# A change to a kernel

A Trainium2 kernel in raw Bass. Each change is traced through the code before it is run; then its result is given, and at the end why.

## The inputs

From the reference program:

~~~python
D_MODEL = 1024
BATCH = 1
SEQ = 512
DEPTH = 2
DEC_BATCH = 8
DEC_SEQ = 8
PAST_LEN = 256
PAGE_SIZE = 128
POOL_WIDTH = D_MODEL // 4
POOL_WINDOWS = (2, 4, 8, 16)
POOL_GROUP_W = POOL_WIDTH // len(POOL_WINDOWS)
POOL_KEEP = max(POOL_WINDOWS) - 1
GMLP_WIDTH = D_MODEL // 4
GMLP_GROUPS = 4
GMLP_GROUP_W = GMLP_WIDTH // GMLP_GROUPS
CHUNK = 128
N_HEADS = 8
HEAD_DIM = 64
N_KV_HEADS = 2
GQA = N_HEADS // N_KV_HEADS
NSA_WIDTH = N_HEADS * HEAD_DIM
ROT_DIM = HEAD_DIM // 4
ROPE_THETA = 500000.0
CMP_LEN = 32
CMP_STRIDE = 16
CMP_HIDDEN = 2 * HEAD_DIM
SEL_LEN = 64
SEL_TOPN = 16
WINDOW = 512
Q_BLOCK = 128
N_EXPERTS = 16
N_EXPERT_GROUPS = 4
EXPERTS_PER_GROUP = N_EXPERTS // N_EXPERT_GROUPS
TOP_K = 2
D_EXPERT = D_MODEL // 4
DN_ALPHA = (2 * DEPTH) ** 0.25
DN_BETA = (8 * DEPTH) ** -0.25
LN_EPS = 1e-5
NEG_INF = -1e30
FORCE = 1e9
IN_SPLITS = (POOL_WIDTH, GMLP_WIDTH, GMLP_WIDTH, NSA_WIDTH, 6 * N_KV_HEADS * HEAD_DIM, 3 * N_HEADS, 3 * D_MODEL)
~~~

The reference program's inputs, by name, type and shape:

~~~text
x_prompt: float32 [1, 512, 1024]
x_sample: float32 [8, 8, 1024]
cache_cmp_kv: float32 [2, 20, 128, 2, 2, 64]
cache_sel_kv: float32 [2, 20, 128, 2, 2, 64]
state_win_kv: float32 [2, 8, 256, 2, 2, 64]
state_pool: float32 [2, 8, 15, 256]
page_table: int32 [8, 2]
w_in: float32 [2, 1024, 5144]
pool_w: float32 [2, 4, 64, 64]
pool_scale: float32 [2, 256]
gmlp_ln_g: float32 [2, 256]
gmlp_ln_b: float32 [2, 256]
gmlp_ws: float32 [2, 4, 128, 128]
gmlp_bs: float32 [2, 4, 128]
cmp_pe: float32 [2, 2, 32, 64]
cmp_w1: float32 [2, 2, 2048, 128]
cmp_b1: float32 [2, 2, 128]
cmp_w2: float32 [2, 2, 128, 64]
w_branch_pool: float32 [2, 256, 1024]
w_branch_gmlp: float32 [2, 256, 1024]
w_branch_nsa: float32 [2, 512, 1024]
w_out: float32 [2, 1024, 1024]
ln1_g: float32 [2, 1024]
ln1_b: float32 [2, 1024]
ln2_g: float32 [2, 1024]
ln2_b: float32 [2, 1024]
w_router: float32 [1024, 16]
b_router: float32 [16]
w_gate: float32 [2, 16, 1024, 256]
w_up: float32 [2, 16, 1024, 256]
w_down: float32 [2, 16, 256, 1024]
~~~

## The kernel

This version passes the check below. Parts that the changes do not touch are left out, as marked.

~~~python
from contextlib import ExitStack
import numpy as np
import concourse.bass as bass
from concourse import mybir
F32 = mybir.dt.float32
F32R = mybir.dt.float32r
I32 = mybir.dt.int32
ALU = mybir.AluOpType
ACT = mybir.ActivationFunctionType
AX = mybir.AxisListType
D, SEQ, L = 1024, 512, 2
B, TS, PAST, PAGE = 8, 8, 256, 128
NS = B * TS
TOK = SEQ + NS
KT_D = D // 128
NT = SEQ // 128
TILES = [128] * NT + [NS]
# ... lines 18 to 20 left out
HD, NH, NKV, GQA = 64, 8, 2, 4
# ... lines 22 to 31 left out
XC = SEQ + B * PAST + CL
HC = XC // 2
NG = XC // CS
NB = NG - 2
# ... lines 36 to 41 left out
for _n, _w in [("ident", 128), ("diag", 128), ("cos", NTT * 8), ("sin", NTT * 8), ("cm", NT * 32), ("cneg", NT * 32),
               ("newneg", 2 * 64), ("scneg", 2 * 128), ("bcur0", 4 * 128), ("bcur", 4 * 128), ("bprev", 4 * 128),
               ("bst", 4 * 64), ("bnew", 4 * 64), ("tri", 128), ("ones", 128), ("e16", 16), ("g4", 4), ("th", 5),
               ("chunk", 32), ("gm", 128), ("gms", 64), ("blk", 4), ("rowhead", 4), ("mhalf", NTT), ("gsel", 256), ("lane", 128), ("tok", NTT)]:
# ... lines 46 to 50 left out
for _n, _w in [("w2", 128), ("poolw", 256), ("wsT", 512), ("bsT", 256), ("pscale", 2), ("b1", 2), ("wss", 32),
# ... lines 52 to 55 left out
def constants():
# ... lines 57 to 67 left out
    pos[NT, :NS] = PAST + r[:NS] % TS
# ... lines 69 to 109 left out
    put("rowhead", (r % 32 // 8)[:, None] == np.arange(4)[None])
    put("mhalf", np.full((128, NTT), -0.5))
    put("lane", np.tile(r, (128, 1)))
    put("tok", np.minimum(np.arange(NTT)[None] * 128 + r[:, None], TOK - 1))
# ... lines 114 to 117 left out
    put("gsel", gs)
# ... lines 119 to 132 left out
def build(nc, io):
    with ExitStack() as ctx:
# ... lines 135 to 147 left out
        k.xT, k.xT_low = two_types(nc, ctx, "xT", [128, KT_D, TOK])
        k.oT, k.oT_low = two_types(nc, ctx, "oT", [128, KT_D, TOK])
# ... lines 150 to 154 left out
        k.ps = ctx.enter_context(nc.psum_tensor("ps", [128, 8, 512], F32))
# ... lines 156 to 164 left out
        with nc.Fori(0, L) as layer:
            k.layer = layer
            with ExitStack() as phase:
# ... lines 168 to 170 left out
                k.uT = sp("uT", [128, 2, TOK])
                k.vn = sp("vn", [128, NTT, 256])
                k.qT = sp("qT", [128, GQA, SEQ])
                k.qsT = sp("qsT", [128, NKV, B, GQA, TS])
                k.KT = sp("KT", [128, 2, NKV, SEQ])
                k.KTs = sp("KT_sample", [128, 2, NS])
                k.kcT = sp("kcT", [128, NKV, 32])
                k.kcsT = sp("kcT_sample", [128, NB - 32])
                k.vblk = sp("vblk", [128, NKV, GQA, HD])
                k.vcs = sp("vcs", [128, NKV, HD])
                k.gates = sp("gates", [128, NTT, 24])
                k.gsr = sp("gates_by_row", [128, 2, NKV, 3])
                with ExitStack() as early:
                    def se(name, shape, dt=F32):
                        return early.enter_context(nc.sbuf_tensor(name, shape, dt))
                    k.XT = se("XT", [128, NKV, 2, HC])
# ... lines 187 to 198 left out
def prologue(k, first_in):
    nc, io = k.nc, k.io
    with nc.Block() as block:
        @block.sync
        def _(sp):
# ... lines 204 to 208 left out
            sp.dma_start(k.x[0:NS, NT, :], io["xs"]).then_inc(k.x_in, 16)
# ... lines 210 to 213 left out
def project(k):
    nc, io, l, ps = k.nc, k.io, k.layer, k.ps
# ... lines 216 to 227 left out
    with ExitStack() as ctx:
# ... lines 229 to 241 left out
        TH = TOK // 2
# ... lines 243 to 249 left out
        def _(sp):
            for u in range(NU):
# ... lines 252 to 257 left out
                if u == RING:
                    sp.dma_start(k.const[:, :], io["consts"]).then_inc(k.const_in, 16)
                    for j in range(B * PAST // PAGE):
                        page = sp.value_load(k.pt[0:1, j:j + 1], min_val=0, max_val=N_POOL - 1)
                        at = (SEQ + j * PAGE) // 2
                        sp.dma_start(k.XT[:, :, :, at:at + PAGE // 2], io["cmp_pages"][l, page]).then_inc(k.pages_in, 16)
                if u == RING + 2:
                    for h in range(NKV):
# ... lines 266 to 271 left out
            for c, (op, os) in enumerate([("o_cmp_p", "o_cmp_s"), ("o_sel_p", "o_sel_s"), ("o_win_p", None)]):
                cols = slice(KV0 + 256 * c, KV0 + 256 * (c + 1))
                sp.dma_start(io[op][l].rearrange("(i p) c -> p i c", p=128), k.z[:, 0:NT, cols]).then_inc(k.stored, 16)
                if os:
                    sp.dma_start(io[os][l], k.z[0:NS, NT, cols]).then_inc(k.stored, 16)
# ... lines 277 to 286 left out
            sp.dma_start(io["o_gmlp_s"][l], k.vn[0:NS, NT, :]).then_inc(k.stored, 16)
        @block.gpsimd
        def _(pool):
            pool.memset(k.z[64:128, NT, :], 0.0).then_inc(z_cleared, 1)
            pool.wait_ge(z_cleared, 1)
            for h in range(NKV):
                other = slice((1 - h) * HD, (2 - h) * HD)
                k.pool.after(pool.memset(k.KT[other, :, h, :], 0.0))
                k.pool.after(pool.memset(k.kcT[other, h, :], 0.0))
# ... lines 296 to 307 left out
        def _(pe):
# ... lines 309 to 343 left out
            for u in range(4 + 4):
                if u == 4:
                    pe.wait_ge(roped, 2)
                for i in range(NT):
# ... lines 348 to 351 left out
                    for h in range(NKV):
                        col = KV0 + 128 * (u - 6) + HD * h
                        for odd in range(2):
                            last = pe.matmul(ps[odd * HD:(odd + 1) * HD, u, h * 256 + i * 64:h * 256 + (i + 1) * 64],
                                             k.z[:, i, col:col + HD], k.ident[:, odd:128:2], start=True, stop=True)
                last.then_inc(t_done, 1)
            pe.wait_ge(t_out, 2)
            for u in range(4):
                src = k.z[0:NS, NT, Q0 + u * 128:Q0 + (u + 1) * 128]
                last = pe.transpose(ps[:, 0, u * NS:(u + 1) * NS], src, k.ident[0:NS, 0:NS])
            last.then_inc(t_done, 1)
            for u in range(2):
                col = KV0 + 256 * (u + 1)
                last = pe.transpose(ps[:, 1, u * NS:(u + 1) * NS], k.z[0:NS, NT, col:col + 128], k.ident[0:NS, 0:NS])
            last.then_inc(t_done, 1)
        @block.scalar
        def _(act):
# ... lines 369 to 397 left out
            act.activation(k.gates[:, :, :], k.z[:, :, G0:G0 + 24], ACT.Tanh, scale=0.5).then_inc(gate_tanh, 1)
            for u in range(8):
                act.wait_ge(t_done, u + 1)
                if u < 4:
                    act.activation(k.qT[:, u, :], ps[:, u, :], ACT.Copy, scale=HD ** -0.5).then_inc(t_out, 1)
                elif u < 6:
                    for h in range(NKV):
                        hs = slice(h * HD, (h + 1) * HD)
                        last = act.copy(k.KT[hs, u - 4, h, :], ps[hs, u, :])
                    last.then_inc(t_out, 1)
                else:
                    act.copy(k.XT[:, :, u - 6, 0:SEQ // 2], ps[:, u, :].rearrange("p (h t) -> p h t", h=2)).then_inc(t_out, 1)
            act.wait_ge(t_done, 9)
            for h in range(NKV):
                hs = slice(h * HD, (h + 1) * HD)
                for i in range(GQA):
                    act.activation(k.qsT[hs, h, :, i, :], ps[hs, 0, i * NS:(i + 1) * NS].rearrange("p (b t) -> p b t", b=B),
                                   ACT.Copy, scale=HD ** -0.5)
            act.wait_ge(t_done, 10)
            act.copy(k.KTs[:, :, :], ps[:, 1, 0:2 * NS].rearrange("p (u t) -> p u t", u=2))
        @block.vector
        def _(dve):
            def rope(base, n, step):
                def half(o):
                    return k.z[:, :, base:base + n * HD].rearrange("p i (h d) -> p i h d", d=HD)[:, :, :, o:o + 8]
                cos = k.c["cos"].rearrange("p (i d) -> p i d", i=NTT).unsqueeze(2).broadcast_to([128, NTT, n, 8])
                sin = k.c["sin"].rearrange("p (i d) -> p i d", i=NTT).unsqueeze(2).broadcast_to([128, NTT, n, 8])
                t = [rt[:, a, 0:NTT * n * 8].rearrange("p (i h d) -> p i h d", i=NTT, h=n) for a in range(4)]
                dve.tensor_tensor(t[0], half(0), cos, ALU.mult)
                dve.tensor_tensor(t[1], half(8), sin, ALU.mult)
                dve.tensor_tensor(t[2], half(8), cos, ALU.mult)
                k.dve.after(dve.tensor_tensor(t[3], half(0), sin, ALU.mult))
                dve.tensor_tensor(half(0), t[0], t[1], ALU.subtract)
                return dve.tensor_tensor(half(8), t[2], t[3], ALU.add)
            def rest(low, src, high):
                return dve.tensor_tensor(low, src, high.bitcast(F32), ALU.subtract)
            def x_low(q):
                ks = slice(2 * q, 2 * q + 2)
                dve.wait_ge(x_hi, q + 1)
                rest(k.xT_low[:, ks, :], k.xT[:, ks, :], xh[:, ks, :]).then_inc(x_lo, 1)
            def w_low(u):
                dve.wait_ge(w_hi, u + 1)
                rest(wl[:, u % RING, 0:width[u]], w32[:, u % RING, 0:width[u]],
                     wh[:, u % HRING, 0:width[u]]).then_inc(w_lo, 1)
            x_low(0)
            w_low(0)
            x_low(1)
            w_low(1)
            x_low(2)
            x_low(3)
            for u in range(2, NU):
                w_low(u)
                if u == 10:
                    dve.wait_ge(k.const_in, 16)
                    dve.wait_ge(z_out, FIRST[2])
                    rope(Q0, NH, HD).then_inc(roped, 1)
                    dve.wait_ge(roped, 1)
                if u == 14:
                    dve.wait_ge(z_out, FIRST[3])
                    for c in range(3):
                        last = rope(KV0 + 256 * c, NKV, HD)
                        if c < 2:
                            k.dve.after(last)
                    last.then_inc(roped, 1)
            dve.wait_ge(z_out, NRES)
            for i in range(NTT):
                last = dve.bn_stats(st[:, i, :], k.z[:, i, V0:V0 + 256])
            k.dve.after(last)
            for i in range(NTT):
                last = dve.bn_aggr(mv[:, i, :], st[:, i, :])
            last.then_inc(stat_ready, 1)
            dve.wait_ge(rstd_ready, 1)
            for i in range(NTT):
                last = dve.tensor_scalar(k.vn[:, i, :], k.z[:, i, V0:V0 + 256], mv[:, i, 0:1], rs[:, i:i + 1],
                                         ALU.subtract, ALU.mult)
            k.dve.after(last)
            dve.wait_ge(small_in, 32)
            k.dve.after(dve.tensor_tensor(k.vn[:, :, :], k.vn[:, :, :],
                                          k.s["vg"].unsqueeze(1).broadcast_to([128, NTT, 256]), ALU.mult))
            dve.tensor_tensor(k.vn[:, :, :], k.vn[:, :, :],
                              k.s["vb"].unsqueeze(1).broadcast_to([128, NTT, 256]), ALU.add).then_inc(vn_ready, 1)
            dve.wait_ge(gate_tanh, 1)
            dve.tensor_scalar(k.gates[:, :, :], k.gates[:, :, :], 0.5, 0.5, ALU.mult, ALU.add)
def mixers(k):
    nc, io, l, ps, c = k.nc, k.io, k.layer, k.ps, k.c
    sem = k.sem
    w1_in, masked = sem("w1_in"), sem("gmlp_masked")
    d_done, d_out, mix_done, mix_out, y_done = (sem("pool_d_done"), sem("pool_d_out"), sem("mix_done"),
                                                sem("mix_out"), sem("pool_y_done"))
    u_done, u1_out, x_ready, th_ready, hid_ready = (sem("cmp_u_done"), sem("cmp_u1_out"), sem("cmp_x_ready"),
                                                    sem("cmp_tanh_ready"), sem("cmp_hid_ready"))
    gr_done, kc_done = sem("gate_rows_done"), sem("kc_done")
    with ExitStack() as ctx:
        def sb(name, shape):
            return ctx.enter_context(nc.sbuf_tensor(name, shape, F32))
        w1 = sb("w1", [128, 2, CS, HID])
        dT = k.oT[:, 0:2, :]
        wmT = sb("wmT", [128, 4, 128])
        wmsT = sb("wmsT", [128, 4, NS])
        u1 = sb("u1", [128, 4, UW])
        bias = sb("cmp_bias", [128, 4])
        spare = k.oT[:, 4:8, :].rearrange("p a t -> p (a t)")
        xh, th, hid = (spare[:, n * 4 * NB:(n + 1) * 4 * NB].rearrange("p (n m) -> p n m", n=4) for n in range(3))
# ... lines 501 to 507 stand in the diff
        @block.tensor
        def _(pe):
            for g in range(4):
                p, half = g // 2, slice(64 * (g % 2), 64 * (g % 2) + 64)
                col = slice(A0 + 64 * g, A0 + 64 * g + 64)
                for i in range(NT):
                    out = ps[half, p, i * 128:(i + 1) * 128]
                    cur = c["bcur0" if i == 0 else "bcur"][:, g * 128:(g + 1) * 128]
                    pe.matmul(out, k.z[:, i, col], cur, start=True, stop=(i == 0))
                    if i:
                        pe.matmul(out, k.z[:, i - 1, col], c["bprev"][:, g * 128:(g + 1) * 128], start=False, stop=True)
                out = ps[half, 2, p * 64:p * 64 + 64]
                pe.matmul(out, k.spool[0:B * KEEP, 64 * g:64 * g + 64], c["bst"][0:B * KEEP, g * 64:g * 64 + 64],
                          start=True, stop=False)
                last = pe.matmul(out, k.z[0:NS, NT, col], c["bnew"][0:NS, g * 64:g * 64 + 64], start=False, stop=True)
            last.then_inc(d_done, 1)
            pe.wait_ge(masked, 1)
            for g in range(4):
                p, half = g // 2, slice(64 * (g % 2), 64 * (g % 2) + 64)
                for i in range(NT):
                    pe.matmul(ps[half, 3 + p, i * 128:(i + 1) * 128], k.vn[:, i, 64 * g:64 * g + 64], wmT[:, g, :],
                              start=True, stop=True)
                last = pe.matmul(ps[half, 5, p * 64:p * 64 + 64], k.vn[0:NS, NT, 64 * g:64 * g + 64],
# ... lines 531 to 546 stand in the diff
                for a in range(2):
                    for j in range(CS // 2):
                        last = pe.matmul(ps[:, BANK[kv][a], 0:2 * UW].rearrange("p (h m) -> p h m", h=2),
# ... lines 550 to 558 stand in the diff
                          k.s["w2"][:, 64:128], start=True, stop=True)
                last = pe.matmul(ps[:, 7, 128 + h * HD:192 + h * HD], hid[:, 2 + h, 32:NB], k.s["w2"][:, 64:128],
                                 start=True, stop=True)
            last.then_inc(kc_done, 1)
        @block.scalar
        def _(act):
            for kv in range(2):
                act.wait_ge(u_done, kv + 1)
                act.copy(u1[:, 2 * kv:2 * kv + 2, :], ps[:, BANK[kv][1], 0:2 * UW].rearrange("p (h m) -> p h m", h=2)
                         ).then_inc(u1_out, 1)
            act.wait_ge(x_ready, 1)
            act.activation(th[:, :, :], hid[:, :, :], ACT.Tanh, scale=0.7978845608028654).then_inc(th_ready, 1)
# ... lines 571 to 578 stand in the diff
            s = k.s
            dve.tensor_tensor(wmT[:, :, :], s["wsT"].rearrange("p (g t) -> p g t", g=4),
                              c["gm"].unsqueeze(1).broadcast_to([128, 4, 128]), ALU.mult)
            dve.tensor_tensor(wmsT[0:NS, :, :].rearrange("p g (b t) -> p g b t", b=B),
                              s["wss"][0:NS].rearrange("p (g t) -> p g t", g=4).unsqueeze(2).broadcast_to([NS, 4, B, TS]),
                              c["gms"][0:NS].rearrange("p (b t) -> p b t", b=B).unsqueeze(1).broadcast_to([NS, 4, B, TS]),
                              ALU.mult).then_inc(masked, 1)
            dve.tensor_copy(k.mk[:, 0:128], k.ident)
            dve.tensor_copy(k.mk[:, 128:256], c["diag"])
            dve.tensor_copy(k.mk[:, 256:512], c["scneg"])
            dve.tensor_copy(k.mk[:, 512:640], c["newneg"])
            dve.wait_ge(d_done, 1)
            dve.tensor_copy(dT[:, :, 0:SEQ], ps[:, 0:2, :])
            dve.tensor_copy(dT[:, :, SEQ:TOK], ps[:, 2, 0:128].rearrange("p (a t) -> p a t", a=2)).then_inc(d_out, 1)
            dve.wait_ge(mix_done, 1)
            bs = s["bsT"].rearrange("p (a t) -> p a t", a=2)
            for p in range(2):
                dve.tensor_tensor(k.oT[:, 2 + p, 0:SEQ].rearrange("p (i t) -> p i t", i=NT),
                                  ps[:, 3 + p, :].rearrange("p (i t) -> p i t", i=NT),
                                  bs[:, p, :].unsqueeze(1).broadcast_to([128, NT, 128]), ALU.add)
            for p in range(2):
                last = dve.tensor_tensor(k.oT[:, 2 + p, SEQ:TOK].rearrange("p (b t) -> p b t", b=B),
                                         ps[:, 5, 64 * p:64 * p + 64].rearrange("p (b t) -> p b t", b=B),
                                         bs[:, p, 0:TS].unsqueeze(1).broadcast_to([128, B, TS]), ALU.add)
# ... lines 603 to 622 stand in the diff
                U = ps[:, BANK[kv][0], h * UW:(h + 1) * UW]
                step(dve.scalar_tensor_tensor(bias[:, n:n + 1], U[:, NB:NB + 1], s["b1"][:, kv:kv + 1],
                                              u1[:, n, NB + 1:NB + 2], ALU.add, ALU.add))
                last = dve.scalar_tensor_tensor(xh[:, n, :], U[:, 0:NB], bias[:, n:n + 1], u1[:, n, 1:NB + 1],
                                                ALU.add, ALU.add)
            step(last)
            step(dve.tensor_tensor(th[:, :, :], xh[:, :, :], xh[:, :, :], ALU.mult))
            step(dve.tensor_scalar(th[:, :, :], th[:, :, :], 0.044715, 1.0, ALU.mult, ALU.add))
            dve.tensor_tensor(hid[:, :, :], th[:, :, :], xh[:, :, :], ALU.mult).then_inc(x_ready, 1)
            dve.wait_ge(th_ready, 1)
# ... lines 633 to 638 stand in the diff
                dve.scalar_tensor_tensor(k.vblk[:, h, :, :],
                                         ps[:, 7, h * HD:(h + 1) * HD].unsqueeze(1).broadcast_to([128, 4, HD]), 0.5,
                                         c["blk"].unsqueeze(2).broadcast_to([128, 4, HD]), ALU.mult, ALU.mult)
def attention(k):
    nc, io, l, ps, c = k.nc, k.io, k.layer, k.ps, k.c
    sem = k.sem
    LAG_T, LAG_V = 2, 3
    units = []
    for t in range(NT):
        units += [("kv", t, kvh, i, br) for kvh in range(NKV) for i in range(GQA) for br in range(2)]
        units.append(("cmp", t, 0, 0, 0))
    for g in range(2):
        for kvh in range(NKV):
            units.append(("scmp", g, kvh, 0, 0))
            units += [("skv", g, kvh, 0, br) for br in range(2)]
    NU = len(units)
    group = [u[1] + (NT if u[0][0] == "s" else 0) for u in units]
    scored = [n for n in range(NU) if units[n][0] != "cmp"]
    order = {n: m for m, n in enumerate(scored)}
    last_of = [max(n for n in range(NU) if group[n] == gr) for gr in range(NT + 2)]
    def on_act(n):
        return n % 2 == 1
    def copied(eng, n):
        if on_act(n):
            eng.wait_ge(pt_by_act, len([m for m in range(n + 1) if on_act(m)]))
        else:
            eng.wait_ge(pt_by_dve, len([m for m in range(n + 1) if not on_act(m)]))
    sel_in, win_in = sem("sel_pages_in"), sem("win_rows_in")
    k.rows_cleared = sem("expert_rows_cleared")
    s_done, masked, p_ready = sem("score_done"), sem("score_masked"), sem("prob_ready")
    cs_done, cs_taken, cs_ready, cp_exp, cp_ready = (sem("cmp_score_done"), sem("cmp_score_taken"), sem("cmp_score_ready"),
                                                     sem("cmp_exp_done"), sem("cmp_prob_ready"))
    weighed = sem("branches_weighed")
    pt_done, pt_by_act, pt_by_dve, av_done = sem("pt_done"), sem("pt_by_act"), sem("pt_by_dve"), sem("av_done")
    o_out, ot_done = sem("o_out"), sem("ot_done")
    with ExitStack() as ctx:
        def sb(name, shape):
            return ctx.enter_context(nc.sbuf_tensor(name, shape, F32))
        sel = sb("sel_pages", [128, B, 2, 256])
        win = sb("win_rows", [128, B, 2, 256])
        P = sb("probs", [128, 3, 512])
        PT = sb("probsT", [128, 2, 512])
        cp = sb("cmp_probs", [128, NT, NH, 32])
        cpf = cp[:, :, :, :].rearrange("p t h c -> p t (h c)")
        mx = sb("row_max", [128, 3])
        mxc = sb("cmp_max", [128, NT, NH])
        cden = sb("cmp_den", [128, NT, NH])
        den = sb("den", [128, 2, 3, 8])
        wgt = sb("wgt", [128, 2, 3, 8])
        acc = sb("acc", [128, 3, 512])
        otm = sb("otm", [128, NT, 512])
        osm = sb("osm", [128, 2, 128])
        block = ctx.enter_context(nc.Block())
        past = (sel, win)
        def vcol(br, kvh):
            return slice(KV0 + 256 * (br + 1) + 128 + kvh * HD, KV0 + 256 * (br + 1) + 128 + (kvh + 1) * HD)
        @block.sync
        def _(sp):
            for j in range(B * PAST // PAGE):
                page = sp.value_load(k.pt[0:1, j:j + 1], min_val=0, max_val=N_POOL - 1)
                sp.dma_start(sel[:, j // 2, j % 2, :], io["sel_pages"][l, page]).then_inc(sel_in, 16)
            sp.dma_start(win[:, :, :, :], io["win_rows"][l]).then_inc(win_in, 16)
            with sp.Fori(0, l * (MAXCH // 2 - 1) + 1):
                sp.sem_inc(k.rows_cleared, 16)
            with sp.Fori(l * (MAXCH // 2 - 1), MAXCH // 2) as p:
                sp.dma_start(io["ys"][bass.ds(p * 256, 256), :].rearrange("(p c) (q e) -> p (c q) e", p=128, e=256),
                             k.zrow[:, :].unsqueeze(1).broadcast_to([128, 8, 256])).then_inc(k.rows_cleared, 16)
        @block.tensor
        def _(pe):
            def scores(n):
                kind, t, kvh, i, br = units[n]
                if kind == "cmp":
                    return
                m = order[n]
                bank = m % 3
                if m >= 3:
                    pe.wait_ge(p_ready, m - 2)
                lo, hi, mcol = {"kv": (t * 128, (t + 1) * 128, 128), "scmp": (0, 128, 256 + 128 * t),
                             "skv": (256, 320, 512 + 64 * t)}[kind]
                pe.matmul(ps[:, bank, lo:hi], k.mk[:, 0:128], k.mk[:, mcol:mcol + hi - lo], start=True,
# ... lines 719 to 723 left out
                elif kind == "scmp":
                    q = k.qsT[:, kvh, 4 * t:4 * t + 4, :, :].rearrange("p b i t -> p (b i t)")
                    last = pe.matmul(ps[:, bank, 0:128], q, k.kcsT[:, :], start=False, stop=True,
# ... lines 727 to 754 left out
            def values(n):
# ... lines 756 to 762 left out
                if kind == "cmp":
                    for h in range(NKV):
                        last = pe.matmul(ps[:, 5, h * 256:(h + 1) * 256], pt[:, h * 128:(h + 1) * 128],
                                         k.vblk[:, h, :, :].rearrange("p i d -> p (i d)"), start=True, stop=True)
                elif kind == "kv":
                    out = ps[:, 6 + br, (kvh * 4 + i) * HD:(kvh * 4 + i + 1) * HD]
# ... lines 769 to 771 left out
                elif kind == "scmp":
                    last = pe.matmul(ps[:, 5, kvh * HD:(kvh + 1) * HD], pt[:, 0:128], k.vcs[:, kvh, :],
                                     start=True, stop=True)
                else:
                    pe.matmul(ps[:, 6 + br, kvh * HD:(kvh + 1) * HD], pt[0:NS, 256:384], k.z[0:NS, NT, vcol(br, kvh)],
                              start=True, stop=False, skip_group_check=True)
                    for b in range(4):
                        for a in range(2):
                            last = pe.matmul(ps[32 * b:32 * b + 32, 6 + br, kvh * HD:(kvh + 1) * HD],
                                             pt[:, a * 128 + 32 * b:a * 128 + 32 * b + 32],
                                             past[br][:, 4 * t + b, a, 128 + kvh * HD:128 + (kvh + 1) * HD],
                                             start=False, stop=(a == 1), skip_group_check=True)
                last.then_inc(av_done, 1)
            for t in range(NT):
                out = ps[:, 6 + t // 2, t % 2 * 256:t % 2 * 256 + 256].rearrange("p (h i c) -> p i h c", h=NKV, i=GQA)
                for i in range(GQA):
                    last = pe.matmul(out[:, i, :, :], k.qT[:, i, t * 128:(t + 1) * 128], k.kcT[:, :, :],
# ... lines 789 to 805 left out
        def copy_probs(eng, copy, n, done):
# ... lines 807 to 812 left out
            if kind == "skv":
                last = copy(PT[0:NS, n % 2, 256:384], ps[0:NS, 3 + n % 2, 256:384])
            last.then_inc(done, 1)
        @block.gpsimd
        def _(pool):
            for gr in range(NT + 2):
                n = (NH if gr < NT else NKV) * HD
# ... lines 820 to 830 left out
        def _(act):
            def probs(n):
# ... lines 833 to 845 left out
                act.activation(P[:, m % 3, 0:w], ps[:, m % 3, 0:w], ACT.Exp, bias=mx[:, m % 3:m % 3 + 1],
# ... lines 847 to 855 left out
            for i in range(GQA):
                act.wait_ge(ot_done, i + 1)
                act.copy(k.oT[:, 4 + i, 0:SEQ], ps[:, i, :])
        @block.vector
        def _(dve):
            step = k.dve.after
            def cmp_softmax(n):
                neg = c["cneg"].rearrange("p (t c) -> p t c", t=NT).unsqueeze(2).broadcast_to([128, NT, NH, 32])
                ok = c["cm"].rearrange("p (t c) -> p t c", t=NT).unsqueeze(2).broadcast_to([128, NT, NH, 32])
# ... lines 865 to 868 left out
                if n == 1:
                    dve.wait_ge(cs_taken, 1)
                    step(dve.tensor_reduce(mxc[:, :, :], cp[:, :, :, :], AX.X, ALU.max))
                    dve.tensor_tensor(cp[:, :, :, :], cp[:, :, :, :], mxc[:, :, :].unsqueeze(3).broadcast_to([128, NT, NH, 32]),
# ... lines 873 to 876 left out
                if n == 7:
                    dve.wait_ge(cp_ready, 1)
                    step(dve.tensor_reduce(cden[:, :, :], cp[:, :, :, :], AX.X, ALU.add))
            def mask(n):
# ... lines 881 to 888 left out
                dve.tensor_reduce(mx[:, m % 3:m % 3 + 1], ps[:, m % 3, 0:w], AX.X, ALU.max, negate=True).then_inc(masked, 1)
            def shapes(gr):
                return (NH, k.gates[:, gr, :].rearrange("p (h c) -> p c h", c=3)) if gr < NT else \
                       (NKV, k.gsr[:, gr - NT, :, :].rearrange("p h c -> p c h"))
            def weights(gr):
                n, gates = shapes(gr)
# ... lines 895 to 901 left out
                step(dve.tensor_tensor(w, w, gates, ALU.mult))
            def weigh(gr):
# ... lines 904 to 907 left out
                for b in range(3):
                    dve.tensor_tensor(acc[:, b, 0:n * HD].rearrange("p (h d) -> p h d", d=HD),
                                      ps[:, 5 + b, 0:n * HD].rearrange("p (h d) -> p h d", d=HD),
                                      wgt[:, gr % 2, b, 0:n].unsqueeze(2).broadcast_to([128, n, HD]), ALU.mult
# ... lines 912 to 925 left out
            for i in range(GQA):
                dve.tensor_copy(k.oT[:, 4 + i, SEQ:TOK].rearrange("p (b t) -> p b t", b=B), src[:, :, i, :])
class Norm:
# ... lines 929 to 948 left out
    def load(self, eng):
        src = self.k.io["ln"][self.k.layer, self.row:self.row + 2, :].unsqueeze(0).broadcast_to([128, 2, D])
# ... lines 951 to 966 left out
    def normalise(self, act, i):
# ... lines 968 to 970 left out
        act.activation(x, x, ACT.Identity, scale=self.rs[0:rows, i:i + 1], bias=self.nb[0:rows, i:i + 1]
                       ).then_inc(self.normed, 1)
    def scale(self, dve, i):
# ... lines 974 to 1005 left out
def merge(k):
    nc, io, l, ps = k.nc, k.io, k.layer, k.ps
# ... lines 1008 to 1016 left out
    with ExitStack() as ctx:
# ... lines 1018 to 1021 left out
        xh = sb("xT_high", [128, KT_D, TOK], F32R)
        oh = sb("oT_high", [128, KT_D, TOK], F32R)
        mT, ml = two_types(nc, ctx, "mergedT", [128, KT_D, TOK])
        mh = sb("mergedT_high", [128, KT_D, TOK], F32R)
        tg = sb("tanh_gate", [128, 2, TOK])
        part = sb("branch_part", [128, TOK])
        wo32 = k.oT[:, :, 0:HALF]
# ... lines 1029 to 1033 left out
        TH = TOK // 2
        HALVES = (slice(0, TH), slice(TH, TOK))
# ... lines 1036 to 1124 left out
        def _(act):
            def x_high(n):
                what, lo, hi = X_PARTS[n]
                src, dst = (k.xT, xh) if what == "x" else (k.oT, oh)
# ... lines 1129 to 1144 left out
            for u in range(NG_):
# ... lines 1146 to 1150 left out
                act.activation(tg[:, u % 2, :].rearrange("p (a t) -> p a t", a=2), ps[:, base:base + 2, 0:TH],
                               ACT.Tanh, scale=0.5).then_inc(g_ready, 1)
# ... lines 1153 to 1166 left out
        def _(dve):
            def rest(low, src, high):
                return dve.tensor_tensor(low, src, high.bitcast(F32), ALU.subtract)
            def x_low(n):
                what, lo, hi = X_PARTS[n]
                low, src, high = (k.xT_low, k.xT, xh) if what == "x" else (k.oT_low, k.oT, oh)
# ... lines 1173 to 1215 left out
            for i in range(NTT + 1):
# ... lines 1217 to 1223 left out
                if i:
                    norm.scale(dve, i - 1)
# ... lines 1226 to 1232 left out
def experts(k):
    nc, io, l, ps, c = k.nc, k.io, k.layer, k.ps, k.c
# ... lines 1235 to 1250 left out
    with ExitStack() as outer:
# ... lines 1252 to 1257 left out
        with ExitStack() as ctx:
# ... lines 1259 to 1263 left out
            both = sb("both", S3)
# ... lines 1265 to 1361 left out
            def _(act):
                act.wait_ge(k.lg_done, NTT)
                act.wait_ge(ex_clear, 1)
                act.activation(ex[:, 0:NT, :], ps[:, LOGITS, 0:NT * E].rearrange("p (i e) -> p i e", i=NT), ACT.Exp, scale=-1.0)
                act.activation(ex[0:NS, NT, :], ps[0:NS, LOGITS, NT * E:NTT * E], ACT.Exp, scale=-1.0).then_inc(ex_ready, 1)
# ... lines 1367 to 1375 left out
                with act.Fori(0, pairs(act)) as p:
                    for a in range(2):
                        act.wait_ge(gu_done, 2 * p + a + 3)
                        act.activation(tgt[a][:, :], ps[:, GB[a], 0:FE], ACT.Tanh, scale=0.5).then_inc(tanh_ready, 1)
# ... lines 1380 to 1420 left out
            def _(dve):
# ... lines 1422 to 1427 left out
                step(dve.tensor_tensor(score[:, :, :], aff[:, :, :], k.br[:, :].unsqueeze(1).broadcast_to(S3), ALU.add))
# ... lines 1429 to 1439 left out
                def first_best(val, out, order, width, tmp):
                    shape = [128, NTT, width]
                    step(dve.tensor_reduce(v[:, 0, :], val, AX.X, ALU.max))
                    step(dve.tensor_tensor(tmp, val, v[:, 0, :].unsqueeze(2).broadcast_to(shape), ALU.is_equal))
                    step(dve.tensor_tensor(tmp, tmp, order.unsqueeze(1).broadcast_to(shape), ALU.mult))
                    step(dve.tensor_reduce(v[:, 1, :], tmp, AX.X, ALU.max))
                    step(dve.tensor_tensor(out, tmp, v[:, 1, :].unsqueeze(2).broadcast_to(shape), ALU.is_equal))
# ... lines 1447 to 1450 left out
                step(dve.tensor_tensor(ms4, s4, G[0].unsqueeze(3).broadcast_to(S4), ALU.mult))
                step(dve.tensor_tensor(ms4, ms4, G[1].unsqueeze(3).broadcast_to(S4), ALU.add))
# ... lines 1453 to 1457 left out
                for a in range(2):
                    step(dve.tensor_tensor(t1[:, :, :], oh[:, a, :, :], aff[:, :, :], ALU.mult))
                    step(dve.tensor_reduce(v[:, a, :], t1[:, :, :], AX.X, ALU.add))
# ... lines 1461 to 1463 left out
                step(dve.tensor_tensor(wt[:, :, :], v[:, 0:2, :], v[:, 2, :].unsqueeze(1).broadcast_to([128, 2, NTT]), ALU.mult))
                dve.wait_ge(rank_done, 1)
                step(dve.tensor_copy(cnt[:, :], ps[:, 1, NTT * E:(NTT + 1) * E]))
                step(dve.tensor_tensor(big[:, 0:5, :], cnt[:, :].unsqueeze(1).broadcast_to([128, 5, E]),
                                       c["th"].unsqueeze(2).broadcast_to([128, 5, E]), ALU.is_gt))
                step(dve.tensor_reduce(nch[:, :], big[:, 0:5, :].rearrange("p m e -> p e m"), AX.X, ALU.add))
# ... lines 1470 to 1472 left out
                step(dve.tensor_copy(t1[:, :, :], basev[:, :].unsqueeze(1).broadcast_to(S3)))
                step(dve.tensor_tensor(t1[:, 0:NT, :], ps[:, 1, 0:NT * E].rearrange("p (i e) -> p i e", i=NT),
                                       t1[:, 0:NT, :], ALU.add))
                step(dve.tensor_tensor(t1[0:NS, NT, :], ps[0:NS, 1, NT * E:NTT * E], t1[0:NS, NT, :], ALU.add))
                for a in range(2):
                    step(dve.tensor_tensor(ms[:, :, :], t1[:, :, :], oh[:, a, :, :], ALU.mult))
                    step(dve.tensor_reduce(slotf[:, a, :], ms[:, :, :], AX.X, ALU.add))
# ... lines 1480 to 1484 left out
                step(dve.tensor_tensor(ge[:, :, :], ln.unsqueeze(2).broadcast_to([128, n2, MAXCH + 3]),
                                       c["chunk"][:, 0:MAXCH + 3].unsqueeze(1).broadcast_to([128, n2, MAXCH + 3]), ALU.is_ge))
                step(dve.tensor_reduce(ln, ge[:, :, 1:MAXCH + 3], AX.X, ALU.add))
                step(dve.scalar_tensor_tensor(ln, ln, -128.0, s2, ALU.mult, ALU.add))
                dve.tensor_tensor(R[:, :, :], ln.unsqueeze(2).broadcast_to([128, n2, 128]),
                                  c["lane"].unsqueeze(1).broadcast_to([128, n2, 128]), ALU.is_equal)
                step(dve.tensor_tensor(C[:, :, :], ge[:, :, 0:MAXCH + 2], ge[:, :, 1:MAXCH + 3], ALU.subtract))
                c4 = C[:, :, :].rearrange("p (a i) c -> p a i c", a=2)
                for a in range(2):
                    last = dve.tensor_tensor(c4[:, a, :, :], c4[:, a, :, :],
                                             c["tok"].unsqueeze(2).broadcast_to([128, NTT, MAXCH + 2]), ALU.mult)
                last.then_inc(lanes_ready, 1)
                chunk = c["chunk"][0:1, :]
                step(dve.tensor_tensor(big[0:1, :, :], cum[0:1, :].unsqueeze(1).broadcast_to([1, 32, E]),
                                       chunk.unsqueeze(2).broadcast_to([1, 32, E]), ALU.is_le))
                step(dve.tensor_reduce(pf[:, 0:32], big[0:1, :, :], AX.X, ALU.add))
# ... lines 1501 to 1504 left out
                step(dve.tensor_tensor(big[0:1, :, 0], chunk, cum[0:1, 0:1].broadcast_to([1, 32]), ALU.is_lt))
                step(dve.tensor_reduce(pf[:, 32:33], big[0:1, :, 0], AX.X, ALU.add))
# ... lines 1507 to 1527 left out
        with ExitStack() as ctx:
# ... lines 1529 to 1555 left out
            def _(dve):
                for i in range(NTT + 1):
# ... lines 1558 to 1566 left out
                    if i:
                        norm.scale(dve, i - 1)
# ... lines 1569 to 1591 left out
def layouts(inp):
# ... lines 1593 to 1595 left out
    xp, xs = a["x_prompt"].reshape(SEQ, D), a["x_sample"].reshape(NS, D)
    out["xp"], out["xs"] = xp, xs
    out["x0T"] = c(np.concatenate([xp, xs], 0).T.reshape(KT_D, 128, TOK).transpose(1, 0, 2))
# ... lines 1599 to 1601 left out
    out["br"] = c(np.broadcast_to(a["b_router"], (128, E)))
# ... lines 1603 to 1605 left out
    pq = pq.reshape(L, D, NKV, GQA, HD).transpose(0, 1, 3, 2, 4).reshape(L, D, 512)
# ... lines 1607 to 1610 left out
    heads = a["w_branch_nsa"].reshape(L, NKV, GQA, HD, D).transpose(0, 2, 1, 3, 4).reshape(L, 4, 128, D)
# ... lines 1612 to 1620 left out
    out["w1"] = c(a["cmp_w1"].reshape(L, 2, CS, 2, HD, HID).transpose(0, 3, 4, 1, 2, 5).reshape(L, 128, 2, CS, HID))
    out["peT"] = c(a["cmp_pe"].reshape(L, 2, CS, 2, HD).transpose(0, 3, 4, 1, 2).reshape(L, 128, 2, CS))
    out["ln"] = c(np.stack([a["ln1_g"], a["ln1_b"], a["ln2_g"], a["ln2_b"]], 1))
    kv = a["cache_cmp_kv"].reshape(L, N_POOL, PAGE // 2, 2, 2, NKV, HD).transpose(0, 1, 3, 6, 5, 4, 2)
    out["cmp_pages"] = c(kv.reshape(L, N_POOL, 128, NKV, 2, PAGE // 2))
# ... lines 1626 to 1631 left out
    out["win_rows"] = c(keys_and_values(win.reshape(L, B, 2, 128, 2, NKV, HD)).transpose(0, 3, 1, 2, 4))
# ... lines 1633 to 1639 left out
    put("w2", a["cmp_w2"].transpose(0, 2, 1, 3))
# ... lines 1641 to 1643 left out
    put("poolw", pw.reshape(L, 2, 128, 128).transpose(0, 2, 1, 3))
    put("wsT", a["gmlp_ws"].transpose(0, 3, 1, 2))
    put("bsT", np.repeat(a["gmlp_bs"], 64, 1).reshape(L, 2, 128, 128).transpose(0, 2, 1, 3))
    put("pscale", a["pool_scale"].reshape(L, 2, 128).transpose(0, 2, 1))
    put("b1", a["cmp_b1"].transpose(0, 2, 1))
    put("wss", np.tile(a["gmlp_ws"][:, :, :TS, :TS].transpose(0, 3, 1, 2), (1, B, 1, 1)))
    put("vg", np.broadcast_to(a["gmlp_ln_g"][:, None], (L, 128, 256)))
    put("vb", np.broadcast_to(a["gmlp_ln_b"][:, None], (L, 128, 256)))
    out["small"] = s
    return out
_OUTS = [("y_p", (SEQ, D)), ("y_s", (NS, D)),
         ("o_cmp_p", (L, SEQ, 256)), ("o_sel_p", (L, SEQ, 256)), ("o_win_p", (L, SEQ, 256)), ("o_pool_p", (L, KEEP, 256)),
         ("o_cmp_s", (L, NS, 256)), ("o_sel_s", (L, NS, 256)), ("o_win_s", (L, B, PAST, 256)),
         ("o_pool_s", (L, B, KEEP, 256)), ("o_gmlp_s", (L, NS, 256))]
def kernel(**inputs):
# ... lines 1659 to 1665 left out
    io["x1"] = nc.dram_tensor("x1_rows", (TOK, D), F32).ap()
# ... lines 1667 to 1670 left out
    kv = (2, NKV, HD)
    return (r["y_p"].reshape(1, SEQ, D), r["y_s"].reshape(B, TS, D),
            r["o_cmp_p"].reshape(L, 1, SEQ, *kv), r["o_sel_p"].reshape(L, 1, SEQ, *kv), r["o_win_p"].reshape(L, 1, SEQ, *kv),
# ... lines 1674 to 1676 left out
~~~

## The check

Each version is built for the chip and then run in the instruction-level simulator with its race detector on. The run must end, and the outputs must be finite and agree with the reference within bounds. A version can fail by a data race, a semaphore race, a deadlock, NaN or inf, wrong values, a read of memory that it has not written, or a refusal by the build. The simulator fills memory that was never written with NaN and refuses most reads of bytes that still belong to an earlier tile.

## Change 1, to the kernel above

~~~diff
--- before.py
+++ after.py
@@ -501,7 +501,7 @@
         hrep = spare[:, 12 * NB:12 * NB + NKV * 4 * 32].rearrange("p (h i c) -> p h i c", h=NKV, i=4)
         gt = sb("gate_tmp", [128, 2, NKV, 3, 4])
         block = ctx.enter_context(nc.Block())
-        BANK = [[0, 1], [3, 4]]
+        BANK = [[0, 1], [6, 7]]
         @block.sync
         def _(sp):
             sp.dma_start(w1[:, :, :, :], io["w1"][l]).then_inc(w1_in, 16)
@@ -531,16 +531,6 @@
                                  wmsT[0:NS, g, :], start=True, stop=True)
             last.then_inc(mix_done, 1)
             pe.wait_ge(d_out, 1)
-            for p in range(2):
-                w = k.s["poolw"][:, p * 128:(p + 1) * 128]
-                pe.matmul(ps[:, 6 + p, :], w, dT[:, p, 0:SEQ], start=True, stop=True)
-                last = pe.matmul(ps[:, 2, 128 + p * 64:192 + p * 64], w, dT[:, p, SEQ:TOK], start=True, stop=True)
-            last.then_inc(y_done, 1)
-            pe.wait_ge(mix_out, 1)
-            for g in range(2):
-                last = pe.matmul(ps[:, 5, 256 + 24 * g:280 + 24 * g], c["gsel"][0:NS, g * 128:(g + 1) * 128],
-                                 k.gates[0:NS, NT, :], start=True, stop=True)
-            last.then_inc(gr_done, 1)
             pe.wait_ge(w1_in, 16)
             pe.wait_ge(k.pages_in, 16 * (B * PAST // PAGE + NKV))
             for kv in range(2):
@@ -550,9 +540,19 @@
                                          w1[:, kv, a * CS // 2 + j, :], k.XT[:, :, kv, j:HC:CS // 2],
                                          start=(j == 0), stop=(j == CS // 2 - 1))
                 last.then_inc(u_done, 1)
+            pe.wait_ge(mix_out, 1)
+            for p in range(2):
+                w = k.s["poolw"][:, p * 128:(p + 1) * 128]
+                pe.matmul(ps[:, 3 + p, :], w, dT[:, p, 0:SEQ], start=True, stop=True)
+                last = pe.matmul(ps[:, 2, 128 + p * 64:192 + p * 64], w, dT[:, p, SEQ:TOK], start=True, stop=True)
+            last.then_inc(y_done, 1)
+            for g in range(2):
+                last = pe.matmul(ps[:, 5, 256 + 24 * g:280 + 24 * g], c["gsel"][0:NS, g * 128:(g + 1) * 128],
+                                 k.gates[0:NS, NT, :], start=True, stop=True)
+            last.then_inc(gr_done, 1)
             pe.wait_ge(hid_ready, 1)
             for h in range(NKV):
-                pe.matmul(ps[h * HD:(h + 1) * HD, 5, 0:NB], k.s["w2"][:, 0:64], hid[:, h, :], start=True, stop=True)
+                pe.matmul(ps[h * HD:(h + 1) * HD, 6, 0:NB], k.s["w2"][:, 0:64], hid[:, h, :], start=True, stop=True)
             pe.wait_ge(hid_ready, 2)
             for h in range(NKV):
                 pe.matmul(ps[:, 7, h * HD:(h + 1) * HD], hrep[:, h, :, :].rearrange("p i c -> p (i c)"),
@@ -571,8 +571,8 @@
             act.wait_ge(kc_done, 1)
             for h in range(NKV):
                 hs = slice(h * HD, (h + 1) * HD)
-                act.activation(k.kcT[hs, h, :], ps[hs, 5, 0:32], ACT.Copy, scale=0.5)
-            act.activation(k.kcsT[:, :], ps[:, 5, 32:NB], ACT.Copy, scale=0.5)
+                act.activation(k.kcT[hs, h, :], ps[hs, 6, 0:32], ACT.Copy, scale=0.5)
+            act.activation(k.kcsT[:, :], ps[:, 6, 32:NB], ACT.Copy, scale=0.5)
         @block.vector
         def _(dve):
             step = k.dve.after
@@ -603,20 +603,6 @@
             last.then_inc(mix_out, 1)
             dve.wait_ge(mix_out, 1)
             dve.tensor_tensor(k.oT[:, 2:4, :], k.oT[:, 2:4, :], k.uT[:, :, :], ALU.mult)
-            dve.wait_ge(y_done, 1)
-            for p in range(2):
-                sc = s["pscale"][:, p:p + 1]
-                dve.tensor_scalar(k.oT[:, p, 0:SEQ], ps[:, 6 + p, :], sc, None, ALU.mult)
-                dve.tensor_scalar(k.oT[:, p, SEQ:TOK], ps[:, 2, 128 + 64 * p:192 + 64 * p], sc, None, ALU.mult)
-            dve.wait_ge(gr_done, 1)
-            for g in range(2):
-                for h in range(NKV):
-                    dve.tensor_tensor(gt[:, g, h, :, :],
-                                      ps[:, 5, 256 + 24 * g + 12 * h:268 + 24 * g + 12 * h].rearrange("p (i c) -> p c i", i=4),
-                                      c["rowhead"].unsqueeze(1).broadcast_to([128, 3, 4]), ALU.mult)
-            step(dve.memset(bias[:, :], 0.0))
-            dve.tensor_reduce(k.gsr[:, :, :, :].rearrange("p g h c -> p (g h c)"),
-                              gt[:, :, :, :, :].rearrange("p g h c i -> p (g h c) i"), AX.X, ALU.add)
             for n in range(4):
                 kv, h = n // 2, n % 2
                 dve.wait_ge(u1_out, kv + 1)
@@ -633,6 +619,20 @@
             dve.scalar_tensor_tensor(hid[:, :, :], th[:, :, :], 1.0, xh[:, :, :], ALU.add, ALU.mult).then_inc(hid_ready, 1)
             dve.wait_ge(hid_ready, 1)
             dve.tensor_copy(hrep[:, :, :, :], hid[:, 2:4, 0:32].unsqueeze(2).broadcast_to([128, NKV, 4, 32])).then_inc(hid_ready, 1)
+            dve.wait_ge(y_done, 1)
+            for p in range(2):
+                sc = s["pscale"][:, p:p + 1]
+                dve.tensor_scalar(k.oT[:, p, 0:SEQ], ps[:, 3 + p, :], sc, None, ALU.mult)
+                dve.tensor_scalar(k.oT[:, p, SEQ:TOK], ps[:, 2, 128 + 64 * p:192 + 64 * p], sc, None, ALU.mult)
+            dve.wait_ge(gr_done, 1)
+            for g in range(2):
+                for h in range(NKV):
+                    last = dve.tensor_tensor(gt[:, g, h, :, :],
+                                      ps[:, 5, 256 + 24 * g + 12 * h:268 + 24 * g + 12 * h].rearrange("p (i c) -> p c i", i=4),
+                                      c["rowhead"].unsqueeze(1).broadcast_to([128, 3, 4]), ALU.mult)
+            step(last)
+            dve.tensor_reduce(k.gsr[:, :, :, :].rearrange("p g h c -> p (g h c)"),
+                              gt[:, :, :, :, :].rearrange("p g h c i -> p (g h c) i"), AX.X, ALU.add)
             dve.wait_ge(kc_done, 1)
             dve.tensor_scalar(k.vcs[:, :, :], ps[:, 7, 128:256].rearrange("p (h d) -> p h d", h=2), 0.5, None, ALU.mult)
             for h in range(NKV):
~~~

### Trace

1. The hunks in diff order.
 - `BANK` becomes `[[0, 1], [6, 7]]`: the compression products for kv=1 move from banks 3 and 4 to 6 and 7.
 - PE: the pool products (`y_done`), `pe.wait_ge(mix_out, 1)` and the gate-row products (`gr_done`) leave their place before the compression products.
 - PE: they return after `u_done`, with `mix_out` now waited first and the pool output in `ps[:, 3 + p, :]`. The `kcT` products move from bank 5 to 6.
 - ACT: `k.kcT` and `k.kcsT` read bank 6.
 - DVE: the `y_done`/`gr_done` consumers and `step(dve.memset(bias[:, :], 0.0))` leave the place before the n loop.
 - DVE: the consumers return after the `hrep` copy, reading `3 + p`, with `step(last)` in place of the memset step.

2. Sizes. XC = 512 + 8·256 + CL. The slices `start j:HC:CS // 2` give NG columns per head. CL and CS come from the inputs as 32 and 16, so XC = 2592, HC = 1296, NG = 162, NB = 160. `U[:, NB:NB + 1]` and `u1[:, n, NB + 1:NB + 2]` need UW of at least 162, and the step-8 slice of 1296 gives 162 columns. So `0:2 * UW` is 324 fp32, inside one bank of 512. The new placement in banks 6 and 7 has the same shape as the old one in 3 and 4.

3. Banks 0 and 1, kv=0. Can PE write them before DVE has copied the pool differences out? DVE runs `dve.tensor_copy(dT[:, :, 0:SEQ], ps[:, 0:2, :])`, then the copy of bank 2 carrying `then_inc(d_out, 1)`. PE still executes `pe.wait_ge(d_out, 1)` before the products. The Trainium skill's PSUM page states that the VectorE queue is strict FIFO, and the increment fires on completion of the second copy, which comes behind the first. `mix_out` no longer stands before kv=0, but it guarded only banks 3 to 5. The overwrite is ordered.

4. Banks 6 and 7, kv=1. In this block, before `u_done`, the printed PE writes are banks 0 to 2 (differences) and 3 to 5 (gMLP). Nothing in the block holds 6 or 7 now that the pool products have left. During these matmuls DVE may read banks 3, 4, 5 for `mix_out`, and ACT may read bank 1 for `u1`. Banks differ, so no collision.

5. Pool products in banks 3 and 4. Does DVE still read gMLP there? It reads `ps[:, 3 + p, :]` for p = 0, 1, then bank 5 twice, and `last.then_inc(mix_out, 1)` sits on the last of these. PE now waits `mix_out` before the first pool product, so banks 3, 4 and 5 are all read out. The bank 2 outputs at 128:256 follow `d_out`, by which bank 2's columns 0:128 were copied. Bank 5's 256:304 also follows `mix_out`. Each output has `start=True, stop=True`, so one group clearing another's bits harms no open sum.

6. Reads of the pool products. DVE waits `y_done`, set on the last of four matmuls; the skill's TensorE page says matmuls start and complete in program order. So banks 3, 4 and 2 are complete, and PE has finished reading `dT`, which is `k.oT[:, 0:2, :]`, when DVE overwrites it. Meanwhile PE may run gate rows in bank 5, or wait, or write 6 and 7 for the final products. While DVE reads 2, 3, 4, PE never returns to those banks. The gate-row reads in bank 5 follow `gr_done`, after which PE writes only 6 and 7. Formerly bank 5 had the `kcT` products too; now it has none.

7. Final products into bank 6 and bank 7. Could U or the kv=1 copy still be read? ACT copies `ps[:, BANK[kv][1], ...]`, bank 7 for kv=1, and increments `u1_out`. DVE waits `u1_out` 2 for n = 2, reads bank 6 as U, then computes `hid` with `hid_ready` 1. PE waits 1 before writing `ps[h * HD:..., 6, 0:NB]`, hence after n = 2, 3 and after the ACT copy. Bank 7 waits for 2. Column ranges are 0:160 in bank 6, and 0:256 in bank 7. The two h writes in bank 6 take partitions 0:64 and 64:128, different quadrants.

8. After `kc_done` ACT reads bank 6 for `kcT` (`[hs, 6, 0:32]`) and `kcsT` (`32:NB`), while DVE reads bank 7 for `vcs` and `vblk`. Different banks. A DVE that arrives late is still in banks 2 to 5. No pairing shares a bank, and write and read columns agree.

9. The removed memset. Did `bias` need zero? `step(dve.scalar_tensor_tensor(bias[:, n:n + 1], ...))` writes each column whole before the `xh` instruction reads it, for n = 0, 1, 2, 3. No other printed reader exists. The memset's other job was a step between the `gt` writes and the reduce. `step(last)` now follows the fourth `gt` write: (g,h) = (0,0), (0,1), (1,0), (1,1). The FIFO places the first three before it, and `bn_stats` followed by `k.dve.after(last)` uses the same form. The reduce is ordered after all four.

10. SBUF liveness. `xh`, `th`, `hid`, `hrep` lie in `k.oT[:, 4:8, :]`: 12·160 + 256 = 2176 of 2304 columns. The delayed pool writes touch `k.oT[:, 0:2, :]` only, gMLP 2:4. `dT` must survive until the late products; nothing writes rows 0:2 between `d_out` and `y_done`. `gt` has its own tensor.

11. Cycles. PE: `masked`, `d_out`, pages and `w1`, `u_done` 1 and 2, `mix_out`, `y_done`, `gr_done`, `hid_ready` 1 and 2, `kc_done`. DVE: `d_done`, `mix_done`, `mix_out`, `u1_out`, `x_ready`, `th_ready`, `hid_ready`, then `y_done`, `gr_done`, `kc_done`. ACT needs `u_done`, `x_ready`, `kc_done`. `mix_out` depends only on `mix_done`, which PE gave before. DVE signals `hid_ready` 2 before waiting `y_done`, and PE gives `y_done` before needing `hid_ready`. No wait closes on itself, and no semaphore gains another incrementer.

12. Operands: each product still reads `poolw`, `gsel`, `gates`, `w2` as before; only bank numbers moved. The next phase writes banks 6 and 7 early, but its matmuls also need `k.kcT` from ACT, and a separate `nc.Block()` holds them; the semantics of its end are left to that construct, which bank 7 already relied on.

13. Weighing. The riskiest new access is the pool product written to banks 3 and 4 over the gMLP results; `pe.wait_ge(mix_out, 1)`, moved in front of it, closes it. The reuse of bank 6 is closed by `hid_ready`. No fault was found; the forecast is a pass.

Verdict before the run: it passes the check (chance of passing: 92 in 100).

### Result

The version passed the check.

## Why change 1 passed

A near version failed with a data race:

~~~text
PsumBankConflict: PSUM bank conflict (core 0): PE WRITE(ps) and the earlier DVE READ(ps) both use PSUM bank 5, partitions 0-31, and nothing orders them: the earlier instruction is DVE instruction #101 and engine PE is only synchronized with DVE instructions through #92.
Prior Instruction I-1785 : DVE TensorTensor out=[dt.float32@gate_tmp_set+36:[[48, 128], [1, 12]]] in=[dt.float32@ps_set+2852:[[4096, 128], [1, 3], [3, 4]], dt.float32@const_set+3533:[[3931, 128], [0, 3], [1, 4]]] op=AluOpType.mult 
[cut]
~~~

From that version to this one:

~~~diff
--- before.py
+++ after.py
@@ -553,5 +553,5 @@
             pe.wait_ge(hid_ready, 1)
             for h in range(NKV):
-                pe.matmul(ps[h * HD:(h + 1) * HD, 5, 0:NB], k.s["w2"][:, 0:64], hid[:, h, :], start=True, stop=True)
+                pe.matmul(ps[h * HD:(h + 1) * HD, 6, 0:NB], k.s["w2"][:, 0:64], hid[:, h, :], start=True, stop=True)
             pe.wait_ge(hid_ready, 2)
             for h in range(NKV):
@@ -572,6 +572,6 @@
             for h in range(NKV):
                 hs = slice(h * HD, (h + 1) * HD)
-                act.activation(k.kcT[hs, h, :], ps[hs, 5, 0:32], ACT.Copy, scale=0.5)
-            act.activation(k.kcsT[:, :], ps[:, 5, 32:NB], ACT.Copy, scale=0.5)
+                act.activation(k.kcT[hs, h, :], ps[hs, 6, 0:32], ACT.Copy, scale=0.5)
+            act.activation(k.kcsT[:, :], ps[:, 6, 32:NB], ACT.Copy, scale=0.5)
         @block.vector
         def _(dve):
@@ -604,5 +604,4 @@
             dve.wait_ge(mix_out, 1)
             dve.tensor_tensor(k.oT[:, 2:4, :], k.oT[:, 2:4, :], k.uT[:, :, :], ALU.mult)
-            step(dve.memset(bias[:, :], 0.0))
             for n in range(4):
                 kv, h = n // 2, n % 2
@@ -629,8 +628,8 @@
             for g in range(2):
                 for h in range(NKV):
-                    dve.tensor_tensor(gt[:, g, h, :, :],
+                    last = dve.tensor_tensor(gt[:, g, h, :, :],
                                       ps[:, 5, 256 + 24 * g + 12 * h:268 + 24 * g + 12 * h].rearrange("p (i c) -> p c i", i=4),
                                       c["rowhead"].unsqueeze(1).broadcast_to([128, 3, 4]), ALU.mult)
-            step(dve.memset(bias[:, :], 0.0))
+            step(last)
             dve.tensor_reduce(k.gsr[:, :, :, :].rearrange("p g h c -> p (g h c)"),
                               gt[:, :, :, :, :].rearrange("p g h c i -> p (g h c) i"), AX.X, ALU.add)
~~~

The risk is PSUM bank reuse once the pool and gate-row products run behind the compression products. In the near version the `kcT` products went to `ps[h * HD:(h + 1) * HD, 5, 0:NB]` behind only `pe.wait_ge(hid_ready, 1)`. DVE raises that count before it waits `gr_done` and reads the gate rows in bank 5, so the wait does not cover those reads. The message names exactly this: a PE write against a DVE `TensorTensor` into `gate_tmp` reading bank 5, with PE synchronized only through an earlier DVE instruction. Columns 0:NB and 256:304 are disjoint, but the Trainium skill's PSUM page makes the unit of conflict bank × quadrant, reads and writes alike.

Here the products go to bank 6, and ACT reads bank 6. Its earlier users are the kv=1 products and DVE's reads of `U`; `hid_ready` 1 comes after those reads. The late DVE reads touch banks 3, 4, 2 and 5, and PE's last writes touch only 6 and 7. The writes into 3, 4 and 5 are held by `pe.wait_ge(mix_out, 1)`.

The near version also differs in its `bias` memsets; the message does not concern them.

The trace in hindsight. Step 7 decided it: bank 6 is written behind `hid_ready` 1, after DVE's reads of `U`; step 6 supplied the other half, that during the late gate-row reads in bank 5 "PE writes only 6 and 7". Step 6 also noted that bank 5 no longer holds the `kcT` products, which is the near version's fault. Recounted: NG 162, NB 160, 324 columns per bank, 2176 of 2304 in `spare`; all hold. 

Step 2 rests on the left-out lines for CL, CS and UW: it takes CL and CS from the inputs and infers UW from the slices. Step 12 leaves the block's end to the construct. The pass settles both for the simulator; the chip is not run.

To carry over. When PE work is moved behind other products and reuses a PSUM bank, check by bank and quadrant, not by column, that the wait before each PE write covers the other engine's last read of that bank, including reads moved later on that engine's queue.
